# A change to a kernel

A Trainium2 kernel in Tile. Each change is traced through the code before it is run; then its result is given, and at the end why.

## The inputs

From the reference program:

~~~python
D_MODEL = 1024
BATCH = 1
SEQ = 256
DEPTH = 2
HEAD_DIM = 64
N_HEADS = D_MODEL // HEAD_DIM
N_HEADS_A = N_HEADS // 2
N_HEADS_B = N_HEADS - N_HEADS_A
WIDTH_A = N_HEADS_A * HEAD_DIM
WIDTH_B = N_HEADS_B * HEAD_DIM
CHUNK = 128
Q_BLOCK = 128
CONV_WIDTH = 3
CONV_DIM = D_MODEL
D_FF = ((8 * D_MODEL // 3 + 127) // 128) * 128
MACARON_WEIGHT = 0.5
N_SUB = 3
N_EVEN = (DEPTH + 1) // 2
N_ODD = DEPTH // 2
EPS = 1e-6
kernel_name = "hybrid_gmlp_stickbreak_shortconv_macaron_adaln"
_drawn_inputs = setup_inputs
def setup_inputs(seed: int = 0) -> dict:
    key = jax.random.key(seed)
    ks = jax.random.split(key, 18)
    f32 = jnp.float32
    D = D_MODEL
    def nrm(k, shape, fan_in):
        return jax.random.normal(k, shape, f32) * (fan_in ** -0.5)
    return {
        "x": jax.random.normal(ks[0], (BATCH, SEQ, D), f32),
        "c": jax.random.normal(ks[1], (BATCH, D), f32),
        "mod_w": nrm(ks[2], (DEPTH, D, 3 * N_SUB * D), D) * 0.5,
        "mod_b": 0.02 * jax.random.normal(ks[3], (DEPTH, 3 * N_SUB * D), f32),
        "norm_g": 1.0 + 0.02 * jax.random.normal(ks[4], (DEPTH, N_SUB, D), f32),
        "ffn_w_gate": nrm(ks[5], (DEPTH, 2, D, D_FF), D),
        "ffn_w_up": nrm(ks[6], (DEPTH, 2, D, D_FF), D),
        "ffn_w_down": nrm(ks[7], (DEPTH, 2, D_FF, D), D_FF),
        "hy_w_in": nrm(ks[8], (N_EVEN, D, 2 * WIDTH_A + 3 * WIDTH_B), D),
        "hy_w_out": nrm(ks[9], (N_EVEN, WIDTH_A + WIDTH_B, D), WIDTH_A + WIDTH_B),
        "gm_vnorm_g": 1.0 + 0.02 * jax.random.normal(ks[10], (N_EVEN, WIDTH_A), f32),
        "gm_w_s": nrm(ks[11], (N_EVEN, N_HEADS_A, CHUNK, CHUNK), CHUNK),
        "gm_b_s": 1.0 + 0.02 * jax.random.normal(ks[12], (N_EVEN, N_HEADS_A, CHUNK), f32),
        "sc_w_in": nrm(ks[13], (N_ODD, D, 3 * CONV_DIM), D),
        "sc_conv_w": nrm(ks[14], (N_ODD, CONV_WIDTH, CONV_DIM), CONV_WIDTH),
        "sc_w_out": nrm(ks[15], (N_ODD, CONV_DIM, D), CONV_DIM),
        "final_norm_g": 1.0 + 0.02 * jax.random.normal(ks[16], (D,), f32),
    }
def setup_inputs(seed=0):
    import zlib
    import numpy as np
    out = dict(_drawn_inputs(seed))
    spreads = {}
    factors = {'norm_g': 3.909, 'gm_vnorm_g': 8.0, 'gm_b_s': 8.0, 'final_norm_g': 2.86}
    for name, (base, spread) in spreads.items():
        noise = np.random.default_rng([zlib.crc32(name.encode()), seed]).standard_normal(out[name].shape)
        drawn = base * np.exp(spread * noise) if base else spread * noise
        out[name] = __import__('jax').numpy.asarray(drawn.astype(out[name].dtype))
    for name, factor in factors.items():
        out[name] = (out[name] * factor).astype(out[name].dtype)
    return out
~~~

## The kernel

This version passes the check below. Parts that the changes do not touch are left out, as marked.

~~~python
from contextlib import ExitStack
import concourse.bass as bass
import concourse.tile as tile
from concourse import mybir
from concourse._compat import with_exitstack
from concourse.masks import make_identity
F32 = mybir.dt.float32
F32R = mybir.dt.float32r
AF = mybir.ActivationFunctionType
ALU = mybir.AluOpType
AX = mybir.AxisListType
P = 128
D = 1024
S = 256
NC = D // P
D_FF = 2816
NFP = D_FF // 256
HD = 64
EPS = 1e-6
NS = 3
XC = S + 2
RAW = 4
HALF = 8
MRAW = 2
LEAD = 5
WARM = (6, 14, 24)
RK = 4
LOW = 3
SLACK = 200.0
AHEAD = 4
class Pace:
    HOP = 120.0
    def __init__(self):
        self.pe = self.dve = self.act = self.pool = self.dma = 0.0
        self.seen = {}
        self.rings = {}
    @staticmethod
    def span(ap):
        pitch = ap.ap[0][0]
        lo = ap.offset % pitch if pitch else ap.offset
        return ap.tensor.name, lo, lo + 1 + sum(abs(st) * (n - 1) for st, n in ap.ap[1:])
    def after(self, engine, ins, outs):
        t = 0.0
        for aps, reads in ((ins, False), (outs, True)):
            for ap in aps:
                name, lo, hi = self.span(ap)
                for (a, b, write, who), when in self.seen.get(name, {}).items():
                    if (write or reads) and a < hi and lo < b:
                        t = max(t, when if who == engine else when + self.HOP)
        return t
    def op(self, engine, cost, ins, outs):
        end = max(getattr(self, engine), self.after(engine, ins, outs)) + cost
        setattr(self, engine, end)
        for aps, write in ((ins, False), (outs, True)):
            for ap in aps:
                name, lo, hi = self.span(ap)
                self.seen.setdefault(name, {})[(lo, hi, write, engine)] = end
        return end
    def put(self, ap, when):
        name, lo, hi = self.span(ap)
        self.seen.setdefault(name, {})[(lo, hi, True, "")] = when
    def last(self, ap):
        return max(self.seen.get(ap.tensor.name, {"": 0.0}).values())
    def ring(self, key, bufs, ap):
        r = self.rings.setdefault(key, [])
        if len(r) >= bufs:
            self.put(ap, self.last(r[-bufs]))
        r.append(ap)
@with_exitstack
def trunk(ctx: ExitStack, tc: tile.TileContext, x, c, mod_w, cols,
# ... lines 71 to 73 left out
    const = ctx.enter_context(tc.tile_pool(name="const", bufs=1))
    rawp = ctx.enter_context(tc.tile_pool(name="raw", bufs=RAW))
    mrawp = ctx.enter_context(tc.tile_pool(name="mraw", bufs=MRAW))
    hip = ctx.enter_context(tc.tile_pool(name="hi", bufs=HALF))
    lop = ctx.enter_context(tc.tile_pool(name="lo", bufs=HALF))
    work = ctx.enter_context(tc.tile_pool(name="work", bufs=2))
    mix = ctx.enter_context(tc.tile_pool(name="mix", bufs=1))
    psg = ctx.enter_context(tc.tile_pool(name="psg", bufs=4, space=bass.MemoryType.PSUM))
    psd = ctx.enter_context(tc.tile_pool(name="psd", bufs=4, space=bass.MemoryType.PSUM))
    ctx.enter_context(tc.manual_schedule())
    clk = Pace()
    def free(ap):
        n = 1
        for d in ap.shape[1:]:
            n *= d
        return n
    def new(pool, tag, name, bufs, shape=(P, S), dtype=F32):
        t = pool.tile(list(shape), dtype, tag=tag, name=name, bufs=bufs)
        clk.ring((id(pool), tag), bufs, t)
        return t
    def gbank(name):
        return new(psg, "g", name, 4, (P, 512))
    def dbank(name):
        return new(psd, "d", name, 4, (P, 512))
    def mm(out_, lhsT, rhs, start, stop):
        n = free(rhs)
        clk.op("pe", max(109.0, n / 2.4 + 2.4) if rhs.dtype == F32R else max(215.0, n / 0.6), [lhsT, rhs], [out_])
        return nc.tensor.matmul(out=out_, lhsT=lhsT, rhs=rhs, start=start, stop=stop, skip_group_check=True)
    def tp(out_, in_, idn):
        clk.op("pe", 110.0, [in_, idn], [out_])
        nc.tensor.transpose(out=out_, in_=in_, identity=idn)
    state = {"on": False, "filling": False}
    def fill_dve(ins, outs):
        if not state["on"] or state["filling"]:
# ... lines 108 to 110 left out
        while True:
# ... lines 112 to 115 left out
            else:
                break
        state["filling"] = False
    def fill_act(ins, outs):
        if not state["on"] or state["filling"]:
            return
        state["filling"] = True
        t = clk.after("act", ins, outs) + 100
        while can_h() and hi_start() + 950 <= t:
            split_hi()
        state["filling"] = False
    def aps(*xs):
        return [x for x in xs if hasattr(x, "tensor")]
    def tt(out_, a, b, op):
        fill_dve([a, b], [out_])
        nc.vector.tensor_tensor(out=out_, in0=a, in1=b, op=op)
        return clk.op("dve", free(out_) / 0.96 + 70, [a, b], [out_])
    def ts(out_, a, s1, s2, op0, op1=None):
        kw = dict(op1=op1) if op1 is not None else {}
        fill_dve(aps(a, s1, s2), [out_])
        nc.vector.tensor_scalar(out=out_, in0=a, scalar1=s1, scalar2=s2, op0=op0, **kw)
        return clk.op("dve", free(out_) / 1.92 + 75, aps(a, s1, s2), [out_])
    def stt(out_, a, s, b, op0, op1):
        fill_dve(aps(a, s, b), [out_])
        nc.vector.scalar_tensor_tensor(out=out_, in0=a, scalar=s, in1=b, op0=op0, op1=op1)
        return clk.op("dve", free(out_) / 0.96 + 130, aps(a, s, b), [out_])
    def copy_v(out_, in_):
        fill_dve([in_], [out_])
        nc.vector.tensor_copy(out=out_, in_=in_)
        return clk.op("dve", free(out_) / 0.96 + 70, [in_], [out_])
    def dot_v(src, dst, scale, init):
        ins = [src, cond] + aps(scale, init)
        fill_dve(ins, [dst, src])
        nc.vector.tensor_tensor_reduce(out=src, in0=src, in1=cond, scale=scale, scalar=init, op0=ALU.mult,
                                       op1=ALU.add, accum_out=dst)
        return clk.op("dve", free(src) / 0.96 + 130, ins, [dst, src])
    def sum_v(out_, in_):
        fill_dve([in_], [out_])
        nc.vector.tensor_reduce(out=out_, in_=in_, axis=AX.X, op=ALU.add)
        return clk.op("dve", free(in_) / 0.96 + 70, [in_], [out_])
    def act(out_, in_, func, **kw):
        extra = aps(kw.get("bias"), kw.get("scale"), kw.get("accum_out"))
        fill_act([in_] + extra, [out_])
        nc.scalar.activation(out=out_, in_=in_, func=func, **kw)
        return clk.op("act", free(out_) * 0.833 + 92 * (1 + len(extra)), [in_] + extra, [out_])
    def cp(out_, in_):
        fill_act([in_], [out_])
        nc.scalar.copy(out=out_, in_=in_)
        return clk.op("act", free(out_) * 0.833 + 92, [in_], [out_])
    def mul(out_, in_, m):
        fill_act([in_] + aps(m), [out_])
        nc.scalar.mul(out=out_, in_=in_, mul=m)
        return clk.op("act", free(out_) * 0.833 + 185, [in_] + aps(m), [out_])
    def table(name):
        clk.act += 1285.0
        nc.scalar.preload_act_table_set(name)
    def mul_p(out_, a, b):
        nc.gpsimd.tensor_tensor(out=out_, in0=a, in1=b, op=ALU.mult)
        return clk.op("pool", free(out_) * 2.0 + 100, [a, b], [out_])
    def keep_if(t, pattern, cmp, mult=-1):
        nc.gpsimd.affine_select(out=t, in_=t, pattern=pattern, base=0, channel_multiplier=mult, compare_op=cmp,
                                fill=0.0)
        return clk.op("pool", free(t) * 1.0 + 110, [t], [t])
    rows_c = const.tile([8, P], F32, name="rows_c")
    nc.sync.dma_start(out=rows_c, in_=c.rearrange("b (r p) -> (b r) p", p=P))
    xT = const.tile([P, NC, S], F32, name="xT")
    for i in range(2):
        nc.sync.dma_start(out=xT[:, 4 * i:4 * i + 4, :], in_=x[:, 4 * i:4 * i + 4, :])
        clk.put(xT[:, 4 * i:4 * i + 4, :], 3600.0 + 1300 * i)
    G0, FG, CW, VG, MB = 0, 48, 56, 80, 84
    cols_sb = const.tile([P, 228], F32, name="cols_sb")
    nc.sync.dma_start(out=cols_sb, in_=cols)
    clk.put(cols_sb, 5500.0)
    cols_a = cols_sb[:, 0:MB]
    cols_b = cols_sb[:, MB:MB + 144].rearrange("p (l r) -> p l r", l=2)
    clk.put(rows_c, 2300.0)
    clk.dma = 5500.0
    ident = const.tile([P, P], F32, name="ident")
    make_identity(nc, ident)
    ones = const.tile([P, 1], F32, name="ones")
    nc.vector.memset(ones, 1.0)
    eps_t = const.tile([P, 1], F32, name="eps_t")
    nc.vector.memset(eps_t, EPS)
    mean_w = const.tile([P, P], F32, name="mean_w")
    nc.gpsimd.memset(mean_w, 1.0 / D)
    neg1 = const.tile([P, P], F32, name="neg1")
    nc.gpsimd.memset(neg1, -1.0)
    negtri = const.tile([P, P], F32, name="negtri")
    nc.gpsimd.memset(negtri, -1.0)
    keep_if(negtri, [[-1, P]], ALU.is_ge, 1)
    cond = const.tile([P, D], F32, name="cond")
    units = []
    order = []
    raws, ready, raw_free = {}, {}, {}
    his, los, h_done = {}, {}, {}
    used = {}
    q = dict(load=0, h=0, l=0, take=0)
    left = {}
    def add_unit(name, pieces, width=1024):
        units.append((name, pieces))
        left[len(units) - 1] = 2
        return len(units) - 1, width
    def add_halves(*us):
        for half in range(2):
            for u, width in us:
                order.append((u, half, width))
    def colunit(w, c0, name):
        return add_unit(name, [(0, 2048, 8, w[:, c0:c0 + 256].rearrange("(k p) n -> p k n", p=P))])
    def rowunit(w, r0, name):
        return add_unit(name, [(0, 2048, 2, w[r0:r0 + 256, :].rearrange("(k p) n -> p k n", p=P))])
    def load():
        u = q["load"]
        name, pieces = units[u]
        raw = new(rawp, "raw", "w_" + name, RAW, (P, 2048))
        for c0, n, k, src in pieces:
            dst = raw[:, c0:c0 + n]
            nc.sync.dma_start(out=dst if k is None else dst.rearrange("p (k n) -> p k n", k=k), in_=src)
            clk.dma = max(clk.dma, clk.last(raw) if raw.tensor.name in clk.seen else 0.0) + n * 1.42
        raws[u], ready[u] = raw, clk.dma + 2000.0
        clk.put(raw, ready[u])
        q["load"] += 1
    def can_load():
        u = q["load"]
        return u < len(units) and (u < RAW or u - RAW in raw_free)
    slots = {}
    extra = {"on": False, "end": 0, "held": 0}
    def slot():
        busy = {k for j, k in slots.items() if j not in used}
        n = HALF + 2 if extra["on"] and q["h"] < extra["end"] else HALF - extra["held"]
        last = {}
        for j, k in slots.items():
            last[k] = max(last.get(k, 0.0), used.get(j, 0.0))
        free_ = [(last.get(k, 0.0), k) for k in range(n) if k not in busy]
        return min(free_) if free_ else None
    def can_h():
        j = q["h"]
        return j < len(order) and order[j][0] in raws and j - q["l"] < 3 and slot() is not None
    def hi_start():
        j = q["h"]
        return max(clk.act, ready[order[j][0]], slot()[0] + clk.HOP)
    def half_tile(j, name, lo):
        k = slots[j]
        if k < HALF:
            return new(lop if lo else hip, "lo" if lo else "hi", name, HALF, (P, 1024), F32R)
        return new(mix, (("qT", "kT"), ("wsT", "vb"))[k - HALF][lo], name, 1, (P, 1024), F32R)
    def split_hi():
        j = q["h"]
        u, half, width = order[j]
        slots[j] = slot()[1]
        hi = half_tile(j, f"h_{units[u][0]}_{half}", 0)[:, 0:width]
        h_done[j] = cp(hi, raws[u][:, half * width:(half + 1) * width])
        his[j] = hi
        q["h"] += 1
    def can_l():
        return q["l"] < q["h"]
    def lo_start():
        return max(clk.dve, h_done[q["l"]] + clk.HOP)
    def split_lo():
        j = q["l"]
        u, half, width = order[j]
        lo = half_tile(j, f"l_{units[u][0]}_{half}", 1)[:, 0:width]
        tt(lo, raws[u][:, half * width:(half + 1) * width], his[j].bitcast(F32), ALU.subtract)
        los[j] = lo
        left[u] -= 1
        if left[u] == 0:
            raw_free[u] = clk.dve
            del raws[u]
        q["l"] += 1
    def take():
        j = q["take"]
        q["take"] += 1
        while q["l"] <= j:
            while can_load():
                load()
            if can_h() and q["h"] <= j:
                split_hi()
            else:
                split_lo()
        return j, his.pop(j), los.pop(j)
    mod_cols = {}
    mod_units = [(l, v) for l in range(2) for v in range(9) if l or v > 1]
# ... lines 297 to 299 left out
    def mod_load():
        i = mq["load"]
        l, v = mod_units[i // 4]
        part = i % 4
        raw = new(mrawp, "mraw", f"mw{l}{v}{part}", MRAW, (P, 2, D))
        nc.sync.dma_start(out=raw, in_=mod_w[l, v, 2 * part:2 * part + 2].rearrange("c p k -> p c k"))
        clk.dma = max(clk.dma, clk.last(raw) if raw.tensor.name in clk.seen else 0.0) + 2600.0
        mod_loaded.append((raw, clk.dma + 2000.0))
        clk.put(raw, clk.dma + 2000.0)
        mq["load"] += 1
    def can_mod_load():
        return mq["load"] < 4 * len(mod_units) and (mq["load"] < MRAW or (mq["load"] - MRAW) in mraw_free)
    def can_mod():
        return mq["step"] // 2 < len(mod_loaded)
    def mod_ready():
        return mod_loaded[mq["step"] // 2][1]
    def mod_step():
# ... lines 317 to 319 left out
        if chunk == 0:
            mod_cols[(l, v)] = const.tile([P, NC], F32, name=f"mod{l}{v}")
# ... lines 322 to 334 left out
    def mod_g(l, v):
        g = G0 + (l * 3 + v // 3) * 8
        return cols_a[:, g:g + 8]
    def mod_need(l, v):
        while mq["step"] < 8 * (mod_units.index((l, v)) + 1):
            mod_step()
    deferred = []
    def defer(t, fn):
        i = len(deferred)
        while i and deferred[i - 1][0] > t:
            i -= 1
        deferred.insert(i, (t, fn))
    def run_deferred(force=False):
        while deferred and (force or deferred[0][0] <= clk.pe):
            if state["on"] and can_l() and q["l"] - q["take"] < LOW and lo_start() <= clk.dve + SLACK:
                split_lo()
            else:
                deferred.pop(0)[1]()
    def pump(mods=True):
        run_deferred()
# ... lines 355 to 370 left out
    def mm3(o, wh, wl, xh, xl, start):
        mm(o, wh, xh, start, False)
        mm(o, wh, xl, False, False)
        mm(o, wl, xh, False, True)
    def enter(l, sub):
        mod_need(l, 3 * sub + 1)
        hh = new(mix, "hh", f"hh{l}{sub}", 1, (P, NC, XC), F32R)
        hl = new(mix, "hl", f"hl{l}{sub}", 1, (P, NC, XC), F32R)
        sh = mod_cols[(l, 3 * sub)].unsqueeze(2).to_broadcast([P, NC, 2])
        cp(hh[:, :, S:XC], sh)
        tt(hl[:, :, S:XC], sh, hh[:, :, S:XC].bitcast(F32), ALU.subtract)
        state["h"] = (hh, hl)
        state["a"] = mod_cols[(l, 3 * sub + 1)]
    def scaled_hi(dt):
        hh, hl = state["h"]
        a = state["a"][:, dt:dt + 1]
        mul(hh[:, dt, 0:S], xT[:, dt, :], a)
    def scaled_lo(dt):
        hh, hl = state["h"]
        a = state["a"][:, dt:dt + 1]
        stt(hl[:, dt, 0:S], xT[:, dt, :], a, hh[:, dt, 0:S].bitcast(F32), ALU.mult, ALU.subtract)
    def square(k):
        sq = new(work, "sq", f"sq{k}", 2, (P, 2, S))
        act(sq, xT[:, 2 * k:2 * k + 2, :], AF.Square)
        state["sq", k] = sq
    def square_sum(k):
        if k == 1:
            state["acc"] = new(work, "e1", "sqacc", 4, (P, 2, S))
            tt(state["acc"], state["sq", 0], state["sq", 1], ALU.add)
        elif k > 1:
            acc, sq = state["acc"], state["sq", k]
            if k == 2:
                tt(acc, acc, sq, ALU.add)
                tt(acc[:, 0], acc[:, 0], acc[:, 1], ALU.add)
            else:
                tt(sq[:, 0], sq[:, 0], sq[:, 1], ALU.add)
                tt(acc[:, 0], acc[:, 0], sq[:, 0], ALU.add)
    def newton(ms, y0, out_, m, eps=0.0):
        stt(m, ms, eps, y0, ALU.add, ALU.mult)
        stt(m, m, -0.5, y0, ALU.mult, ALU.mult)
        stt(out_, m, 1.5, y0, ALU.add, ALU.mult)
    def rstd(name):
        pr = dbank("pr_" + name)
        o = pr[:, 0:S]
        mm(o, mean_w, state["acc"][:, 0, :], True, True)
        y0 = new(work, "e1", "y0_" + name, 4)
        m = new(work, "e1", "m_" + name, 4)
        r = new(work, "e1", "r_" + name, 4)
        act(y0, o, AF.Ln, bias=eps_t[:, 0:1])
        t = act(y0, y0, AF.Exp, scale=-0.5)
        defer(t, lambda: newton(o, y0, r, m, EPS))
        return r
    def modulate(l, sub, r, dc, t1s):
        hh, hl = state["h"]
        a = mod_cols[(l, 3 * sub + 1)]
        sh = mod_cols[(l, 3 * sub)]
        for d in (dc, dc + 1):
            if d < NC:
                t1s[d] = new(work, "t1", f"t1{l}{sub}{d}", 4)
                stt(t1s[d], xT[:, d, :], a[:, d:d + 1], r, ALU.mult, ALU.mult)
                act(hh[:, d, 0:S], t1s[d], AF.Identity, bias=sh[:, d:d + 1])
        for d in (dc - 2, dc - 1):
            if d >= 0:
                stt(hl[:, d, 0:S], t1s[d], sh[:, d:d + 1], hh[:, d, 0:S].bitcast(F32), ALU.add, ALU.subtract)
    def unfold(ps, r, name):
        col = new(work, "col", "col" + name, 4, (P, 1))
        copy_v(col, ps[:, S:S + 1])
        t = new(work, "t1", "unf" + name, 4)
        tt(t, ps[:, 0:S], r, ALU.mult)
        return t, col
# ... lines 441 to 456 left out
    def proj_entry(name, l, sub):
# ... lines 458 to 470 left out
        return ps, r
    def down_steps(banks, operand, first):
        ah, al = operand()
        for k in range(2):
            j, wh, wl = take()
            for dt in range(NC):
                mm3(banks[dt // 2][:, (dt % 2) * S:(dt % 2 + 1) * S], wh[:, dt * P:(dt + 1) * P],
                    wl[:, dt * P:(dt + 1) * P], ah[:, k, :], al[:, k, :], first and k == 0 and dt % 2 == 0)
                if dt == 3:
                    pump()
                if dt < NC - 1:
                    yield
            used[j] = clk.pe
            pump()
            yield
    def down(banks, ah, al, first):
        for _ in down_steps(banks, lambda: (ah, al), first):
            pass
    def down_last(banks, ah, al, g, hi, lo):
        parts = [take() for _ in range(2)]
        for b in range(4):
            dts = (2 * b, 2 * b + 1)
            def change(dt, b=b):
                stt(xT[:, dt, :], banks[b][:, (dt % 2) * S:(dt % 2 + 1) * S], g[:, dt:dt + 1], xT[:, dt, :],
                    ALU.mult, ALU.add)
# ... lines 496 to 502 left out
            def update(b=b, dts=dts):
                for dt in dts:
                    change(dt, b)
                if lo is None:
                    hi(b)
                    return
                square(b)
                for dt in dts:
                    hi(dt)
            def finish(b=b):
                square_sum(b)
                for dt in (2 * b, 2 * b + 1):
                    lo(dt)
            defer(clk.pe, update)
            if lo is not None:
                defer(clk.pe + 1400, finish)
            if b == 3:
                for part in parts:
                    used[part[0]] = clk.pe
            pump(mods=False)
    def split_act(src, name):
        ah = new(work, "ah", "ah" + name, 4, (P, 2, S), F32R)
        al = new(work, "al", "al" + name, 4, (P, 2, S), F32R)
        t = cp(ah, src)
        defer(t, lambda: tt(al, src, ah.bitcast(F32), ALU.subtract))
        return ah, al
    def ffn_order(l, i, n0):
        wg, wu, wd = ffn_w_gate[l, i], ffn_w_up[l, i], ffn_w_down[l, i]
        for kind, n in ffn_plan(n0):
            if kind == "gu":
                add_halves(colunit(wg, n * 256, f"g{l}{i}_{n}"), colunit(wu, n * 256, f"u{l}{i}_{n}"))
            else:
                add_halves(rowunit(wd, n * 256, f"d{l}{i}_{n}"))
    def ffn_plan(n0):
        done = 0
        for fp in range(n0, NFP):
            yield "gu", fp
            if fp >= max(n0, 1) + 1:
                for _ in range(min(2, fp - 1 - done)):
                    yield "d", done
                    done += 1
        while done < NFP:
            yield "d", done
            done += 1
    def ffn(l, i, nxt, begun=None):
        sub = 2 * i
        n0 = 0 if begun is None else NS
        acts = {}
        def swiglu_act(t, fp, gates, ups, wait=0.0):
            act_t = new(work, "act", "act" + t, 2, (P, 2, S))
            sgs = []
            def silus():
                for j in range(2):
                    sg = new(work, "sg", f"sg{t}_{j}", 2)
                    src, b = gates(j)
                    t_sg = act(sg, src, AF.Silu, bias=b)
                    sgs.append(sg)
                defer(t_sg, muls)
            def muls():
                for j in range(2):
                    src, col = ups(j)
                    if col is None:
                        tt(act_t[:, j, :], src, sgs[j], ALU.mult)
                    else:
                        stt(act_t[:, j, :], src, col, sgs[j], ALU.add, ALU.mult)
                acts[fp] = split_act(act_t, t)
            defer(clk.pe + wait, silus)
        for fp in range(n0):
            swiglu_act(f"{l}{i}_{fp}", fp, lambda j, fp=fp: (begun[2 * fp + j][:, 0:S], 0.0),
                       lambda j, fp=fp: (begun[2 * fp + j][:, S:2 * S], None), 2600.0 * fp)
        banks = None
        for kind, n in ffn_plan(n0):
            t = f"{l}{i}_{n}"
            if kind == "gu" and n == 0:
                ps, r = proj_entry("pe" + t, l, sub)
                table("silu_and_others")
                def gates(j, ps=ps, r=r, t=t):
                    u, col = unfold(ps[0][j], r, f"g{t}{j}")
                    return u, col[:, 0:1]
                def ups(j, ps=ps, r=r, t=t):
                    u, col = unfold(ps[1][j], r, f"u{t}{j}")
                    return u, col[:, 0:1]
                swiglu_act(t, n, gates, ups)
            elif kind == "gu":
                bank = dbank if n == max(n0, 1) else gbank
                pa = [bank(f"pf{t}_{j}") for j in range(2)]
                proj(2, [[(pa[0][:, 0:S], True), (pa[1][:, 0:S], True)],
                         [(pa[0][:, S:2 * S], False), (pa[1][:, S:2 * S], False)]])
                swiglu_act(t, n, lambda j, pa=pa: (pa[j][:, 0:S], 0.0), lambda j, pa=pa: (pa[j][:, S:2 * S], None))
                if n == NFP - 1:
                    defer(clk.pe, lambda: table("natural_log_exp_and_others"))
            else:
                while n not in acts:
                    run_deferred(True)
                if banks is None:
                    banks = [dbank(f"pd{l}{i}_{b}") for b in range(4)]
                if n < NFP - 1:
                    down(banks, *acts[n], n == 0)
                else:
                    run_deferred(True)
                    mod_need(l, 3 * sub + 2)
                    hi, lo = nxt()
                    down_last(banks, *acts[n], mod_cols[(l, 3 * sub + 2)], hi, lo)
    def hybrid_order():
        w_in, w_out = hy_w_in[0], hy_w_out[0]
        def rows4(c0, part, name):
            return add_unit(name, [(0, 2048, 4, w_in[part * 512:(part + 1) * 512, c0:c0 + 512].rearrange(
                "(k p) n -> p k n", p=P))])
        add_halves(colunit(w_in, 1024, "q0"), colunit(w_in, 1536, "k0"))
        add_halves(colunit(w_in, 1280, "q1"))
        add_halves(colunit(w_in, 1792, "k1"))
        for c0, name in ((512, "v"), (2048, "vb")):
            for part in range(2):
                add_halves(rows4(c0, part, f"{name}{part}"))
        for j in range(2):
            add_halves(colunit(w_in, 256 * j, f"uu{j}"))
        for j in (2, 3, 0, 1):
            add_halves(rowunit(w_out, 256 * j, f"ho{j}"))
    def hybrid(nxt):
        hh, hl = state["h"]
        extra["held"] = 1
        ps0, r = proj_entry("peh", 0, 1)
        def proj_t(ps, width):
            outs = [(ps[:, 0:S], True), (ps[:, S:2 * S], False)]
            parts = None
            for k0 in range(0, NC, width):
                parts = proj(1, [outs], S, range(k0, k0 + width), parts)
                yield
        def proj_n(ps):
            for quarter in range(4):
                j, wh, wl = take()
                for k in range(2):
                    kc = quarter * 2 + k
                    for t in range(2):
                        xh = hh[:, kc, t * P:(t + 1) * P]
                        xl = hl[:, kc, t * P:(t + 1) * P]
                        w1 = wh[:, k * 512:(k + 1) * 512]
                        w2 = wl[:, k * 512:(k + 1) * 512]
                        mm(ps[t], xh, w1, kc == 0, False)
                        mm(ps[t], xh, w2, False, False)
                        mm(ps[t], xl, w1, False, kc == 7)
                    if k == 1:
                        used[j] = clk.pe
                    pump()
                    yield
        def run(gen):
            for _ in gen:
                pass
        qT = new(mix, "qT", "qT", 1, (P, 4, S))
        kT = new(mix, "kT", "kT", 1, (P, 4, S))
        def first_qk():
            for j in range(2):
                u, col = unfold(ps0[0][j], r, f"q{j}")
                ts(qT[:, j, :], u, col[:, 0:1], HD ** -0.5, ALU.add, ALU.mult)
                u, col = unfold(ps0[1][j], r, f"k{j}")
                ts(kT[:, j, :], u, col[:, 0:1], None, ALU.add)
        defer(clk.pe + 4000, first_qk)
        psq = dbank("pq1")
        run(proj_t(psq, 4))
        defer(clk.pe, lambda: act(qT[:, 2:4, :], psq.rearrange("p (j s) -> p j s", j=2), AF.Copy,
                                  scale=HD ** -0.5))
        psk = dbank("pk1")
        run(proj_t(psk, 4))
        defer(clk.pe, lambda: cp(kT[:, 2:4, :], psk.rearrange("p (j s) -> p j s", j=2)))
        wsT = new(mix, "wsT", "wsT", 1, (P, 8, P))
        nc.sync.dma_start(out=wsT, in_=gm_w_s)
        keep_if(wsT, [[0, 8], [1, P]], ALU.is_ge)
        bs_bc = mix.tile([P, 4, P], F32, tag="bs_bc", name="bs_bc")
        bsv = gm_b_s[0].rearrange("(j e) t -> e j t", e=2)
        for e in range(2):
            nc.sync.dma_start(out=bs_bc[64 * e:64 * e + 64, :, :], in_=bsv[e:e + 1].to_broadcast([64, 4, P]))
        v = new(hip, "hi", "v", HALF, (P, 2, 512), F32R).bitcast(F32)
        uT = new(lop, "lo", "uT", HALF, (P, 4, S), F32R).bitcast(F32)
        vs = mix.tile([P, 16], F32, tag="vs", name="vs")
        vl = mix.tile([P, 16], F32, tag="vl", name="vl")
        vy = mix.tile([P, 16], F32, tag="vy", name="vy")
        def gelu_v(pv):
            table("gelu_and_others")
            for t in range(2):
                act(v[:, t, :], pv[t], AF.Gelu)
            vq = [new(work, "e1", f"vq{t}", 4, (P, 512)) for t in range(2)]
            for t in range(2):
                act(vq[t], v[:, t, :], AF.Square)
            t_v = clk.act
            table("natural_log_exp_and_others")
            def norm_v():
                for t in range(2):
                    sum_v(vs[:, 8 * t:8 * t + 8], vq[t].rearrange("p (h d) -> p h d", d=HD))
                ts(vs, vs, 1.0 / HD, EPS, ALU.mult, ALU.add)
                act(vl, vs, AF.Ln)
                defer(act(vy, vl, AF.Exp, scale=-0.5), scale_v)
            def scale_v():
                newton(vs, vy, vl, vs)
                for t in range(2):
                    v3 = v[:, t, :].rearrange("p (h d) -> p h d", d=HD)
                    tt(v3, v3, vl[:, 8 * t:8 * t + 8].to_broadcast([P, 8, HD]), ALU.mult)
            defer(t_v, norm_v)
        pv = [dbank(f"pv{t}") for t in range(2)]
        run(proj_n(pv))
        defer(clk.pe, lambda: gelu_v(pv))
        vb = new(mix, "vb", "vb", 1, (P, 2, 512))
        def fills():
            pvb = [dbank(f"pvb{t}") for t in range(2)]
            yield from proj_n(pvb)
            for t in range(2):
                defer(clk.pe, lambda t=t: cp(vb[:, t, :], pvb[t]))
            for j in range(2):
                pu = dbank(f"pu{j}")
                yield from proj_t(pu, 2)
                defer(clk.pe, lambda j=j, pu=pu: cp(uT[:, 2 * j:2 * j + 2, :],
                                                    pu.rearrange("p (j s) -> p j s", j=2)))
        filler = fills()
        def fill(n):
            for _ in range(n):
                next(filler, None)
        zs, ws, pys, yb = {}, {}, {}, []
        def diag(t):
            tv = t[:, 0:256].rearrange("p (b t) -> p b t", b=2)
            keep_if(tv, [[0, 2], [1, P]], ALU.is_gt)
        def scores(h):
            z = gbank(f"z{h}")
            r0 = 64 * (h % 2)
            qs = qT[r0:r0 + 64, h // 2, :]
            ks = kT[r0:r0 + 64, h // 2, :]
            for i, (s, t) in enumerate(((0, 0), (1, 1), (0, 1))):
                mm(z[:, i * P:(i + 1) * P], ks[:, s * P:(s + 1) * P], qs[:, t * P:(t + 1) * P], i == 0, True)
            zz = z[:, 0:384]
            sp = new(work, "e1", f"sp{h}", 4, (P, 384))
            def chain():
                act(sp, zz, AF.Abs)
                act(sp, sp, AF.Exp, scale=-1.0)
                defer(act(sp, sp, AF.Ln, bias=1.0), softplus)
            def softplus():
                stt(sp, zz, 0.0, sp, ALU.max, ALU.add)
                diag(sp)
                zs[h] = (z, sp)
            defer(clk.pe, chain)
        def tails(h):
            while h not in zs:
                run_deferred(True)
            z, sp = zs.pop(h)
            zz = z[:, 0:384]
            mm(zz, negtri, sp, False, False)
            mm(z[:, 256:384], neg1, sp[:, 128:256], False, True)
            w = new(work, "ah", f"w{h}", 4, (P, 384), F32R).bitcast(F32)
            def weights():
                act(w, zz, AF.Exp)
                diag(w)
                ws[h] = w
            defer(clk.pe, weights)
        def values(h):
            while h not in ws:
                run_deferred(True)
            w = ws.pop(h)
            hp, r0 = h // 2, 64 * (h % 2)
            if h % 2 == 0:
                pys[hp] = (dbank if hp < 2 else gbank)(f"py{hp}")
            py = pys[hp]
            for i, (s, t, src) in enumerate(((0, 0, 0), (0, 1, 2), (1, 1, 1))):
                mm(py[r0:r0 + 64, t * P:(t + 1) * P], vb[:, s, h * HD:(h + 1) * HD], w[:, src * P:(src + 1) * P],
                   i == 0, i == 2)
            if h % 2 == 1:
                if hp % 2 == 0:
                    ah = new(work, "ah", f"yh{hp}", 4, (P, 2, S), F32R)
                    al = new(work, "al", f"yl{hp}", 4, (P, 2, S), F32R)
                    yb.append((ah, al))
                ah, al = yb[-1]
                def keep():
                    defer(cp(ah[:, hp % 2, :], py[:, 0:S]), keep_lo)
                def keep_lo():
                    tt(al[:, hp % 2, :], py[:, 0:S], ah[:, hp % 2, :].bitcast(F32), ALU.subtract)
                defer(clk.pe, keep)
        yas = [new(work, "act", f"ya{j}", 2, (P, 2, S)) for j in range(2)]
        def gating(j):
            pg = dbank(f"pg{j}")
            for i in range(2):
                hp = 2 * j + i
                for e in range(2):
                    for n in range(2):
                        h = 2 * hp + e
                        mm(pg[64 * e:64 * e + 64, i * S + n * P:i * S + (n + 1) * P], v[:, n, h * HD:(h + 1) * HD],
                           wsT[:, h, :], i == 0 and n == 0, True)
            def keep():
                for i in range(2):
                    hp = 2 * j + i
                    bb = bs_bc[:, hp, :].unsqueeze(1).to_broadcast([P, 2, P])
                    stt(yas[j][:, i, :].rearrange("p (n t) -> p n t", n=2),
                        pg[:, i * S:(i + 1) * S].rearrange("p (n t) -> p n t", n=2),
                        cols_a[:, VG + hp:VG + hp + 1], bb, ALU.mult, ALU.add)
            defer(clk.pe, keep)
        split_a = {}
        def gelu_u():
            table("gelu_and_others")
            act(uT, uT, AF.Gelu)
            t_u = clk.act
            table("natural_log_exp_and_others")
            def keep():
                for j in range(2):
                    tt(yas[j], yas[j], uT[:, 2 * j:2 * j + 2, :], ALU.mult)
                    split_a[j] = split_act(yas[j], f"ya{j}")
                    used["v"] = clk.dve
            defer(t_u, keep)
        banks = []
        out_b = None
        for i in range(11):
            if i < 8:
                scores(i)
            fill((3, 3, 2, 1, 2, 1, 2, 1, 1, 1, 1)[i])
            if 0 <= i - 2 < 8:
                tails(i - 2)
            if i == 9:
                defer(clk.pe, gelu_u)
            if i in (5, 6):
                gating(i - 5)
            if i >= 7:
                if i == 7:
                    run(filler)
                    run_deferred(True)
                    banks += [dbank(f"pdh_{b}") for b in range(4)]
                    out_b = down_steps(banks, lambda: yb[0], True)
                for _ in range(4):
                    next(out_b, None)
            if 0 <= i - 3 < 8:
                values(i - 3)
        run(out_b)
        run_deferred(True)
        down(banks, *yb[1], False)
        while 1 not in split_a:
            run_deferred(True)
        extra["end"] = len(order)
        down(banks, *split_a[0], False)
        run_deferred(True)
        mod_need(0, 5)
        hi, lo = nxt()
        down_last(banks, *split_a[1], mod_cols[(0, 5)], hi, lo)
    def conv_order():
        w_in, w_out = sc_w_in[0], sc_w_out[0]
        for j in range(4):
            add_halves(colunit(w_in, 1024 + 256 * j, f"cc{j}"), colunit(w_in, 2048 + 256 * j, f"cx{j}"))
            add_halves(colunit(w_in, 256 * j, f"cb{j}"))
            if j >= 1:
                add_halves(rowunit(w_out, 256 * (j - 1), f"co{j - 1}"))
        add_halves(rowunit(w_out, 768, "co3"))
    def conv(nxt):
        banks = None
        acts = {}
        for j in range(4):
            if j == 0:
                pa, r = proj_entry("pec", 1, 1)
                bank = dbank
            else:
                pa = [gbank(f"pc{j}_{i}") for i in range(2)]
                proj(2, [[(pa[0][:, 0:S], True), (pa[1][:, 0:S], True)],
                         [(pa[0][:, S:2 * S], False), (pa[1][:, S:2 * S], False)]])
                bank = gbank
            y = new(work, "act", f"cy{j}", 2, (P, 2, S))
            def gate_c(j=j, pa=pa, y=y):
                cgs = []
                for i in range(2):
                    cg = new(work, "sg", f"cg{j}_{i}", 2)
                    if j == 0:
                        u, col = unfold(pa[0][i], r, f"c{i}")
                        act(cg, u, AF.Identity, bias=col[:, 0:1])
                    else:
                        cp(cg, pa[i][:, 0:S])
                    cgs.append(cg)
                for i in range(2):
                    dt = 2 * j + i
                    p = new(work, "t1", f"cp{j}_{i}", 4, (P, XC))
                    nc.vector.memset(p[:, 0:2], 0.0)
                    clk.op("dve", 70.0, [], [p[:, 0:2]])
                    if j == 0:
                        u, col = unfold(pa[1][i], r, f"x{i}")
                        stt(p[:, 2:S + 2], u, col[:, 0:1], cgs[i], ALU.add, ALU.mult)
                    else:
                        tt(p[:, 2:S + 2], pa[i][:, S:2 * S], cgs[i], ALU.mult)
                    yi = y[:, i, :]
                    def cw(k):
                        return cols_a[:, CW + 8 * k + dt:CW + 8 * k + dt + 1]
                    ts(yi, p[:, 0:S], cw(0), None, ALU.mult)
                    for k in (1, 2):
                        stt(yi, p[:, k:k + S], cw(k), yi, ALU.mult, ALU.add)
            defer(clk.pe + (4000 if j == 0 else 0), gate_c)
            pb = bank(f"pcb{j}")
            proj(1, [[(pb[:, 0:S], True), (pb[:, S:2 * S], False)]])
            def gate_b(j=j, pb=pb, y=y):
                tt(y, y, pb.rearrange("p (i s) -> p i s", i=2), ALU.mult)
                acts[j] = split_act(y, f"c{j}")
            defer(clk.pe, gate_b)
            if j >= 1:
                while j - 1 not in acts:
                    run_deferred(True)
                if banks is None:
                    banks = [dbank(f"pdc_{b}") for b in range(4)]
                down(banks, *acts[j - 1], j == 1)
        run_deferred(True)
        mod_need(1, 5)
        hi, lo = nxt()
        down_last(banks, *acts[3], mod_cols[(1, 5)], hi, lo)
    def begin(l, sub):
        enter(l, sub)
        return scaled_hi, scaled_lo
    def final():
        state["final"] = [new(mix, tag, tag + "_fin", 1, (P, NC, XC)) for tag in ("hh", "hl")]
        return final_hi, None
    def final_hi(b):
        xg, sq = state["final"]
        def gain(dt, on_act):
            col = cols_a[:, FG + dt:FG + dt + 1]
            if on_act:
                mul(xg[:, dt, 0:S], xT[:, dt, :], col)
            else:
                ts(xg[:, dt, 0:S], xT[:, dt, :], col, None, ALU.mult)
        if b == 3:
            for dt in (6, 7):
                act(sq[:, dt, 0:S], xT[:, dt, :], AF.Square)
                gain(dt - 2, False)
            for dt in (6, 7):
                gain(dt, True)
            return
        act(sq[:, 2 * b:2 * b + 2, 0:S], xT[:, 2 * b:2 * b + 2, :], AF.Square)
        if b < 2:
            for dt in (2 * b, 2 * b + 1):
                gain(dt, True)
        if b > 0:
            o = sq[:, 2 * b - 2, 0:S]
            tt(o, o, sq[:, 2 * b - 1, 0:S], ALU.add)
    ncol = NS * 256
    start_units = [add_unit(f"s{dc}", [(i * ncol, ncol, None, w[0, 0, dc * P:(dc + 1) * P, 0:ncol])
# ... lines 932 to 941 left out
    def start_mod(dc):
# ... lines 943 to 945 left out
        elif dc == MRAW:
            parts = [new(mix, tag, f"mws{dc}" + tag, 1, (P, D)) for tag in ("wsT", "vb")]
        else:
            pool, tag = (hip, "hi") if dc % 2 else (lop, "lo")
            parts = [new(pool, tag, f"mws{dc}_{v}", HALF, (P, D), F32R).bitcast(F32) for v in range(2)]
        for v in (1, 0):
            nc.sync.dma_start(out=parts[v], in_=mod_w[0, v, dc])
# ... lines 953 to 960 left out
    table("natural_log_exp_and_others")
    pw = dbank("pt_warm")
    def warm(n):
        for i in range(n):
            tp(pw[:, 0:P], ident, ident)
    ce = const.tile([8, P], F32, name="ce")
    act(ce, rows_c, AF.Exp, scale=-1.0)
    sel = new(hip, "hi", "sel", HALF, (P, 1024), F32R).bitcast(F32)[0:8].rearrange("p (r m) -> p r m", r=8)
    copy_v(sel, ident[0:8, 0:8].unsqueeze(2).to_broadcast([8, 8, P]))
    ts(ce, ce, 1.0, None, ALU.add)
    nc.vector.reciprocal(ce, ce)
    clk.op("dve", 120.0, [ce], [ce])
# ... lines 973 to 992 left out
    y0, m0, r0 = (new(work, "e1", name, 4) for name in ("y0_start", "m_start", "r_start"))
# ... lines 994 to 996 left out
    def prepare(l):
        bv = cols_b[:, l, :].rearrange("p (s v r) -> p s v r", s=3, v=3)
        gv = cols_a[:, G0 + 24 * l:G0 + 24 * l + 24].rearrange("p (s r) -> p s r", s=3)
        lo_s = 1 - l
        stt(bv[:, lo_s:, 1], bv[:, lo_s:, 1], 1.0, gv[:, lo_s:], ALU.add, ALU.mult)
        for sub in (0, 2):
            ts(bv[:, sub, 2], bv[:, sub, 2], 0.5, None, ALU.mult)
    newton(pr, y0, r0, m0, EPS)
    xnT = [mix.tile([P, 4, S], F32, tag=tag, name="xn" + tag) for tag in ("qT", "kT")]
# ... lines 1006 to 1014 left out
    m_sh = const.tile([P, NC], F32, name="mod00")
    m_a = const.tile([P, NC], F32, name="mod01")
    mod_cols[(0, 0)], mod_cols[(0, 1)] = m_sh, m_a
    def start_col(dc, v):
        one = slice(dc, dc + 1)
        if v:
            dot_v(mws[dc][1], m_a[:, one], cols_a[:, G0 + dc:G0 + dc + 1], cols_b[:, 0, 8 + dc:9 + dc])
        else:
            dot_v(mws[dc][0], m_sh[:, one], 1.0, cols_b[:, 0, one])
    def start_h(dc):
        one = slice(dc, dc + 1)
        t1 = new(work, "t1", f"t1s{dc}", 4)
        act(t1, xnT[dc // 4][:, dc % 4, :], AF.Identity, scale=m_a[:, one], bias=m_sh[:, one])
        cp(hh[:, dc, 0:S], t1)
        return t1
# ... lines 1030 to 1080 left out
    xg, sq = state["final"]
# ... lines 1082 to 1090 left out
    fm = const.tile([P, 2], F32, name="fm")
    fy = const.tile([P, 2], F32, name="fy")
    fr = const.tile([P, 2], F32, name="fr")
# ... lines 1094 to 1108 left out
_OUTS = [((1, 256, 1024), 'float32')]
def _laid_out(i):
    import numpy as np
    def rows(*names):
        return [np.reshape(i[n], (-1, P)) for n in names]
# ... lines 1114 to 1123 left out
def kernel(**inputs):
# ... lines 1125 to 1131 left out
    for name, laid in _laid_out({k: _np.asarray(v) for k, v in inputs.items()}).items():
        a = _np.ascontiguousarray(laid)
        arrays[f"in_{name}_dram"] = a
        args.append(nc.dram_tensor(f"in_{name}_dram", a.shape, _mybir.dt.from_np(a.dtype), kind="ExternalInput").ap())
    for i, (shape, dtype) in enumerate(_OUTS):
        dt = _mybir.dt.from_np(_np.dtype(dtype))
        args.append(nc.dram_tensor(f"out_{i}_dram", shape, dt, kind="ExternalOutput").ap())
# ... lines 1139 to 1143 left out
~~~

## The check

Each version is built for the chip and then run in the instruction-level simulator with its race detector on. The run must end, and the outputs must be finite and agree with the reference within bounds. A version can fail by a data race, a semaphore race, a deadlock, NaN or inf, wrong values, a read of memory that it has not written, or a refusal by the build. The simulator fills memory that was never written with NaN and refuses most reads of bytes that still belong to an earlier tile. Tile gives a tile its slot at its first write; tiles of one tag take their slots in the order in which the code first writes them, while other ready work may be reordered; a deadlock over slots is found when the kernel is built. The race detector takes semaphore waits and drains, with what follows from them, as order. Queue order serves between TensorE's matmuls and transposes, except in the row-tile case below; on another engine it does not order a compute instruction's write after an earlier compute instruction's read, whatever the distance. It also counts as data races, when nothing orders them, two engines on one PSUM bank and 32-partition quadrant, reads included; two matmuls from different row tiles of one tiling mode into one bank and quadrant; and two Pool instructions in which different Q7 cores both read or both write the same 16 partitions, the cores being counted from each operand's start partition. A wait on an engine's compute instruction covers its earlier compute instructions. Most reads of SBUF or PSUM bytes last written under another tensor's name are refused, padding included.

## Change 1, to the kernel above

~~~diff
--- before.py
+++ after.py
@@ -198,11 +198,13 @@
     nc.vector.memset(eps_t, EPS)
     mean_w = const.tile([P, P], F32, name="mean_w")
     nc.gpsimd.memset(mean_w, 1.0 / D)
-    neg1 = const.tile([P, P], F32, name="neg1")
-    nc.gpsimd.memset(neg1, -1.0)
-    negtri = const.tile([P, P], F32, name="negtri")
-    nc.gpsimd.memset(negtri, -1.0)
-    keep_if(negtri, [[-1, P]], ALU.is_ge, 1)
+    neg1 = const.tile([P, P], F32R, name="neg1")
+    negtri = const.tile([P, P], F32R, name="negtri")
+    minus = new(lop, "lo", "minus", HALF, (P, 1024), F32R).bitcast(F32)[:, 0:P]
+    nc.gpsimd.memset(minus, -1.0)
+    nc.gpsimd.tensor_copy(out=neg1, in_=minus)
+    keep_if(minus, [[-1, P]], ALU.is_ge, 1)
+    nc.gpsimd.tensor_copy(out=negtri, in_=minus)
     cond = const.tile([P, D], F32, name="cond")
     units = []
     order = []
@@ -650,12 +652,21 @@
                 pass
         qT = new(mix, "qT", "qT", 1, (P, 4, S))
         kT = new(mix, "kT", "kT", 1, (P, 4, S))
+        kT1 = [new(work, "al", f"kT1{k}", 4, (P, 2, S), F32R).bitcast(F32) for k in range(2)]
+        kTs = [[kT[:, 2 * k:2 * k + 2, :] for k in range(2)], kT1]
+        heads = [slice(64 * e, 64 * e + 64) for e in range(2)]
+        for e in range(2):
+            for k in range(2):
+                zeros = kTs[e][k][heads[1 - e]]
+                nc.gpsimd.memset(zeros, 0.0)
+                clk.op("pool", 600.0, [], [zeros])
         def first_qk():
             for j in range(2):
                 u, col = unfold(ps0[0][j], r, f"q{j}")
                 ts(qT[:, j, :], u, col[:, 0:1], HD ** -0.5, ALU.add, ALU.mult)
                 u, col = unfold(ps0[1][j], r, f"k{j}")
-                ts(kT[:, j, :], u, col[:, 0:1], None, ALU.add)
+                for e in range(2):
+                    ts(kTs[e][0][heads[e], j, :], u[heads[e]], col[heads[e], 0:1], None, ALU.add)
         defer(clk.pe + 4000, first_qk)
         psq = dbank("pq1")
         run(proj_t(psq, 4))
@@ -663,7 +674,10 @@
                                   scale=HD ** -0.5))
         psk = dbank("pk1")
         run(proj_t(psk, 4))
-        defer(clk.pe, lambda: cp(kT[:, 2:4, :], psk.rearrange("p (j s) -> p j s", j=2)))
+        def second_k():
+            for e in range(2):
+                cp(kTs[e][1][heads[e]], psk[heads[e]].rearrange("p (j s) -> p j s", j=2))
+        defer(clk.pe, second_k)
         wsT = new(mix, "wsT", "wsT", 1, (P, 8, P))
         nc.sync.dma_start(out=wsT, in_=gm_w_s)
         keep_if(wsT, [[0, 8], [1, P]], ALU.is_ge)
@@ -718,32 +732,38 @@
         zs, ws, pys, yb = {}, {}, {}, []
         def diag(t):
             tv = t[:, 0:256].rearrange("p (b t) -> p b t", b=2)
-            keep_if(tv, [[0, 2], [1, P]], ALU.is_gt)
+            return keep_if(tv, [[0, 2], [1, P]], ALU.is_gt)
         def scores(h):
             z = gbank(f"z{h}")
-            r0 = 64 * (h % 2)
-            qs = qT[r0:r0 + 64, h // 2, :]
-            ks = kT[r0:r0 + 64, h // 2, :]
+            qs = qT[:, h // 2, :]
+            ks = kTs[h % 2][h // 4][:, h // 2 % 2, :]
             for i, (s, t) in enumerate(((0, 0), (1, 1), (0, 1))):
                 mm(z[:, i * P:(i + 1) * P], ks[:, s * P:(s + 1) * P], qs[:, t * P:(t + 1) * P], i == 0, True)
             zz = z[:, 0:384]
-            sp = new(work, "e1", f"sp{h}", 4, (P, 384))
+            sl = new(work, "e1", f"sp{h}", 4, (P, 384), F32R)
+            sp = sl.bitcast(F32)
             def chain():
                 act(sp, zz, AF.Abs)
                 act(sp, sp, AF.Exp, scale=-1.0)
                 defer(act(sp, sp, AF.Ln, bias=1.0), softplus)
             def softplus():
                 stt(sp, zz, 0.0, sp, ALU.max, ALU.add)
-                diag(sp)
-                zs[h] = (z, sp)
+                defer(diag(sp), halves)
+            def halves():
+                sh = new(work, "sq", f"sh{h}", 2, (P, 384), F32R)
+                def rest():
+                    tt(sl, sp, sh.bitcast(F32), ALU.subtract)
+                    zs[h] = (z, sh, sl)
+                defer(cp(sh, sp), rest)
             defer(clk.pe, chain)
         def tails(h):
             while h not in zs:
                 run_deferred(True)
-            z, sp = zs.pop(h)
+            z, sh, sl = zs.pop(h)
             zz = z[:, 0:384]
-            mm(zz, negtri, sp, False, False)
-            mm(z[:, 256:384], neg1, sp[:, 128:256], False, True)
+            for part in (sh, sl):
+                mm(zz, negtri, part, False, False)
+                mm(z[:, 256:384], neg1, part[:, 128:256], False, part is sl)
             w = new(work, "ah", f"w{h}", 4, (P, 384), F32R).bitcast(F32)
             def weights():
                 act(w, zz, AF.Exp)
@@ -754,12 +774,12 @@
             while h not in ws:
                 run_deferred(True)
             w = ws.pop(h)
-            hp, r0 = h // 2, 64 * (h % 2)
+            hp, c0 = h // 2, S * (h % 2)
             if h % 2 == 0:
                 pys[hp] = (dbank if hp < 2 else gbank)(f"py{hp}")
             py = pys[hp]
             for i, (s, t, src) in enumerate(((0, 0, 0), (0, 1, 2), (1, 1, 1))):
-                mm(py[r0:r0 + 64, t * P:(t + 1) * P], vb[:, s, h * HD:(h + 1) * HD], w[:, src * P:(src + 1) * P],
+                mm(py[:, c0 + t * P:c0 + (t + 1) * P], vb[:, s, hp * P:(hp + 1) * P], w[:, src * P:(src + 1) * P],
                    i == 0, i == 2)
             if h % 2 == 1:
                 if hp % 2 == 0:
@@ -768,9 +788,13 @@
                     yb.append((ah, al))
                 ah, al = yb[-1]
                 def keep():
-                    defer(cp(ah[:, hp % 2, :], py[:, 0:S]), keep_lo)
+                    for e in range(2):
+                        t_h = cp(ah[heads[e], hp % 2, :], py[heads[e], e * S:(e + 1) * S])
+                    defer(t_h, keep_lo)
                 def keep_lo():
-                    tt(al[:, hp % 2, :], py[:, 0:S], ah[:, hp % 2, :].bitcast(F32), ALU.subtract)
+                    for e in range(2):
+                        tt(al[heads[e], hp % 2, :], py[heads[e], e * S:(e + 1) * S],
+                           ah[heads[e], hp % 2, :].bitcast(F32), ALU.subtract)
                 defer(clk.pe, keep)
         yas = [new(work, "act", f"ya{j}", 2, (P, 2, S)) for j in range(2)]
         def gating(j):
@@ -804,26 +828,30 @@
             defer(t_u, keep)
         banks = []
         out_b = None
+        def beside(n):
+            if out_b is None:
+                fill(n)
+            else:
+                for _ in range(3 * n):
+                    next(out_b, None)
         for i in range(11):
+            if i == 8:
+                run(filler)
+                run_deferred(True)
+                banks += [dbank(f"pdh_{b}") for b in range(4)]
+                out_b = down_steps(banks, lambda: yb[0], True)
+            if 0 <= i - 3 < 8:
+                values(i - 3)
+            if i in (5, 6):
+                gating(i - 5)
             if i < 8:
                 scores(i)
-            fill((3, 3, 2, 1, 2, 1, 2, 1, 1, 1, 1)[i])
+            if i == 9:
+                defer(clk.pe, gelu_u)
+            beside(1)
             if 0 <= i - 2 < 8:
                 tails(i - 2)
-            if i == 9:
-                defer(clk.pe, gelu_u)
-            if i in (5, 6):
-                gating(i - 5)
-            if i >= 7:
-                if i == 7:
-                    run(filler)
-                    run_deferred(True)
-                    banks += [dbank(f"pdh_{b}") for b in range(4)]
-                    out_b = down_steps(banks, lambda: yb[0], True)
-                for _ in range(4):
-                    next(out_b, None)
-            if 0 <= i - 3 < 8:
-                values(i - 3)
+            beside(1)
         run(out_b)
         run_deferred(True)
         down(banks, *yb[1], False)
~~~

### Trace

1. The diff in order, no judgement yet.
   - Constants: `neg1` and `negtri` become F32R, filled by Pool copies from `minus`, a new tile on tag "lo".
   - `kT1`: two tiles on tag "al". `kTs[e][k]` pairs `kT` (even heads) with `kT1` (odd heads). Four Pool memsets zero the opposite 64 partitions.
   - `first_qk` and `second_k` write 64-partition halves.
   - `scores` contracts 128 partitions. `sp` is a view of the F32R tile `sl` ("e1"), and `sh` is new on tag "sq", 2 bufs.
   - `tails` makes two passes (`sh`, `sl`) into the z bank.
   - `values` writes all 128 rows, at column `c0 = S * (h % 2)`. `keep` and `keep_lo` read by head half.
   - Main loop: `values(i-3)` moves to the top, the `fill(...)` tuple becomes two `beside(1)` calls, and the out projection starts at i == 8.

2. Constants. `minus` is memset, copied to `neg1`, masked in place, then copied to `negtri`. All of it is SBUF on Pool, so legal, and -1.0 and 0.0 are exact in any rounding. Each byte of `minus[:, 0:P]` is written before it is read. This closes.

3. Are any rows of the padded keys unwritten? For e=0 the memsets cover `kT[64:128]`, both halves; for e=1 they cover `kT1[k][0:64]`. Data for e=0 goes to rows 0-63 and for e=1 to rows 64-127, with k=0 from `first_qk` and k=1 from `second_k`. Head 5: `kTs[1][1][:, 0, :]`, q from `qT[:, 2, :]`. Rows 0-63 multiply by zero, and rows 64-127 are head 5. Head 0 uses `kTs[0][0][:, 0, :]`. The indices agree.

4. Slots on "al": `kT1` takes two, `yl0` and `yl2` take two, and the later `ya` splits need the `kT1` slots. Their last reader is `scores(7)`, emitted at i=7, before `gelu_u` is deferred at i=9. No cycle.

5. z bank bits. `scores` has start only on i == 0, so columns 128 and 256 find clear bits and overwrite. `tails` then adds four matmuls with start False, in queue order on TensorE. By the Trainium skill's PSUM page a matmul without `first_mm` accumulates where the bit is set, and the `scores` matmuls have set the bits of their columns, so softplus values add onto intact scores. The decomposition `sh + sl` is sound: `sl` is written in place from `sp - sh` at identical addresses.

6. Can `sh` with 2 bufs lock? `sh(i)` reuses the slot of `sh(i-2)`, read by `tails(i-2)`. A forced `run_deferred(True)` inside `tails` could emit `halves(i)` first. ScalarE would then wait for a TensorE matmul whose inputs `sh(i-2)` and `sl(i-2)` are emitted earlier, since the deferred list is sorted by time. Nothing waits back.

7. `values` in the new form. h even writes columns 0-255 and h odd 256-511, which is 2048 bytes, one bank. For h odd, i == 0 with start clears the bits of the even half too, but that group is finished and its data stays. For each h, t=1 first overwrites (bit clear) and then accumulates. `keep` reads `py[heads[e], e*S:(e+1)*S]`, which is head 2hp+e. Correct, provided that `vb` holds values.

8. Who writes `vb` before the first `values`? Its only writer after `vb = new(mix, "vb", "vb", 1, (P, 2, 512))` is inside `fills()`:
   `yield from proj_n(pvb)` followed by `defer(clk.pe, lambda t=t: cp(vb[:, t, :], pvb[t]))`.
   `proj_n` loops `for quarter in range(4)`, `for k in range(2)`, with `pump()` and `yield` inside the k loop: 8 yields. So the copies are deferred only in the ninth `next(filler)`, and that same call goes on into `proj_t`.

9. Steps in the version before: the tuple gives 3, 3, 2, 1 for i = 0..3. After i=2 there are 8, and at i=3 the ninth defers the copies. `values(0)` stands at the end of i=3, after `tails(1)`. The ninth call goes through `proj`, whose lines are left out. The old order thus has the ninth step before `values(0)`, which fits a passing kernel.

10. Steps in the new version. `out_b` is None until i=8, so `beside(1)` is `fill(1)`.
    - i=0: 2 steps in total. i=1: 4. i=2: 6; `tails(0)` is issued between the two.
    - i=3: `values(i - 3)` is the first thing done, with 6 steps taken, quarter 3 of the vb projection not begun.
    - i=4: `values(1)` comes with 8 steps taken. The copies are still not deferred.
    - i=4, first `beside`: ninth step, and the copies are queued.
    - i=5: `values(2)` is the first one that can follow a write of `vb`.
    - i=7: 16 steps, and the filler has made its last yield.

11. Does a forced flush at `values(0)` help? `while h not in ws: run_deferred(True)` executes what is in `deferred`, at most with some `split_lo` calls between, and the two `cp(vb...)` calls are not in the list until step 9. No line in `values` waits for `vb`. The matmul `mm(py[...], vb[:, s, hp * P:(hp + 1) * P], w[...])` for heads 0 and 1 is therefore traced before any write of tile `vb`. Dependencies follow trace order, so the later copy becomes a write after this read, and no wait brings the copy forward.

12. What lies in those bytes? Tag "vb" was used earlier by `start_mod` (`mws{dc}vb`), and possibly by halves from `half_tile`. The read meets another tile's bytes under the name `vb`, or a tile with no slot yet. Either way it reads memory that the tile has not written.

13. The remaining places. Loop tail: i=8 runs the filler, flushes, opens `pdh` banks and starts `out_b`. `yb[0]` is complete, since `values(3)` was at i=6. Steps then go 6, 12, 18 against 16, with `run(out_b)` finishing harmlessly. "ah" at i=9..10 holds yh0, yh2, w6 and w7, four slots, and the `ya` splits follow releases.

14. Weighing. The padded keys, split softplus, PSUM bits and slots close. The loop reordering does not: `values(0)` and `values(1)` use `vb` before the ninth filler step, on every schedule, since the order is fixed by the Python trace. The forecast is a read of unwritten or foreign memory at head 0. A less likely face of the same fault is a build stop on a tile read before it has a slot.

Verdict before the run: it reads memory that it has not written, or goes out of bounds (chance of passing: 4 in 100).

### Result

The version deadlocked.

~~~text
DeadlockException: Deadlock detected!
Tile w7_3419 (needed by I-3439, InstActivation from kernel.py::159) is waiting for a slot of tag 'ah' of pool 'work' (bufs=4); all of that tag's slots are held by ahya0_3432, ahya1_3436, yh0_3103, yh2_3363.
Tile w_u01_1_3483 (needed by I-3484, InstDMACopy from kernel.py::234) is waiting for a slot of tag 'raw' of pool 'raw' (bufs=4); all of that tag's slots are held by w_g01_0_3077, w_g01_1_3320, w_ho1_3071, w_u01_0_3194.
If the tiles on a line above must be live at the same time, raise bufs= for their tag or give some of them another tag.
  line 1167, in kernel: with _tile.TileContext(nc) as tc:
~~~

## Trying a fix

The message says `w7` (I-3439) waits for tag `ah` (bufs=4), held by `ahya0`, `ahya1`, `yh0` and `yh2`. At i == 9 the changed loop defers `gelu_u` before `tails(7)`, so both `split_act` copies come before `w7`. `yh0` needs 16 `out_b` steps. Only 12 precede i == 10, where `values(7)`, needing `w7`, stands before the rest on TensorE, so the wait closes a cycle. The `raw` line likely follows from it. The moved `gelu_u` sets it off; deferring it after `tails(7)` puts `w7` first without another buffer. The same reordering also starves `vb`, as steps 8 to 11 hold: six filler steps precede `values(0)`, and the ninth queues its copies. Three steps before the loop supply nine, and a flush emits the copies.

~~~diff
--- before.py
+++ after.py
@@ -835,5 +835,8 @@
                 for _ in range(3 * n):
                     next(out_b, None)
+        fill(3)
         for i in range(11):
+            if i == 3:
+                run_deferred(True)
             if i == 8:
                 run(filler)
@@ -847,9 +850,9 @@
             if i < 8:
                 scores(i)
-            if i == 9:
-                defer(clk.pe, gelu_u)
             beside(1)
             if 0 <= i - 2 < 8:
                 tails(i - 2)
+            if i == 9:
+                defer(clk.pe, gelu_u)
             beside(1)
         run(out_b)
~~~

Equal deferred times keep insertion order, so `w7` precedes `gelu_u`. With `yh0` and `yh2` held, `w7` and `ahya0` fit; `ahya1` can wait for `values(7)`, which no longer depends on it. Nine filler steps and the flush put both `vb` copies before `values(0)`. The remaining risk is the shifted order of splits and of `sh` on its two slots: a flush could place a copy ahead of its releasing matmul. That seems unlikely, since `tails(0)` precedes the flush. Chance of passing: 77 in 100.

The patched version was refused by the build.

~~~text
DOES NOT COMPILE: [INTERNAL_ERROR] [NCC_INLA001] Unhandled exception with message: === BIR verification failed ===
Reason: Instruction output is consumed by FP32r matmult I-3060 but is not rounded to FP32r
Instruction: I-2987
Opcode: Activation
Instruction Source: (Activation: I-2987)Source Kernel "kernel:"File "kernel.py",line 159
Output index: 0
Argument AP:
Access Pattern: [[384,128],[1,384]]
Offset: 0
Memory Location: {sp0_2975}@SB<0,154368>(128x1536)#Internal DebugInfo: <sp0_2975||[128, 384]>
[cut]
~~~

### A second try, on top of the first

The run shows the first patch removed the deadlock: the build now gets past scheduling, and a fault it hid shows. Matmul I-3060 reads `sp0_2975` as FP32r, but Activation I-2987 writes those bytes without rounding. In `scores`, `sl` is the F32R tile and `sp = sl.bitcast(F32)` its plain view; `chain` and `softplus` write the view before `rest` writes `sl` in place. The verifier wants these writers rounded, so step 5's in-place form is refused. The message is cut, but `sp1` to `sp7` share the lines. Rounding `sp` itself would lose the low half, so `sl` needs its own tile. `sh`, `neg1` and `negtri` have only F32R writers. `sl` fits tag `e1`, as `sp` is released once `rest` has read it; tag `al` is full.

~~~diff
--- before.py
+++ after.py
@@ -741,6 +741,5 @@
                 mm(z[:, i * P:(i + 1) * P], ks[:, s * P:(s + 1) * P], qs[:, t * P:(t + 1) * P], i == 0, True)
             zz = z[:, 0:384]
-            sl = new(work, "e1", f"sp{h}", 4, (P, 384), F32R)
-            sp = sl.bitcast(F32)
+            sp = new(work, "e1", f"sp{h}", 4, (P, 384))
             def chain():
                 act(sp, zz, AF.Abs)
@@ -753,4 +752,5 @@
                 sh = new(work, "sq", f"sh{h}", 2, (P, 384), F32R)
                 def rest():
+                    sl = new(work, "e1", f"sl{h}", 4, (P, 384), F32R)
                     tt(sl, sp, sh.bitcast(F32), ALU.subtract)
                     zs[h] = (z, sh, sl)
~~~

Each `sl` tile is now written only by the F32R subtraction, and `sp` feeds no matmul, so the verifier has no unrounded writer there. Tag `e1` must hold at most `sl(i-2)`, `sl(i-1)`, `sp(i)` and either `sl(i)` or `sp(i-1)`: four of four, at no extra space. The risk is the tight count beside `vq0` and `vq1`, whose release by `norm_v` is deferred earlier, or a race that the refused build had not yet reached. Chance of passing: 77 in 100.

The patched version passed the check.

The run confirms that the check accepts slot order, rounding and `vb` together; it was not run on a chip. For the check the patch cures both refusals. No run tested the `vb` edits alone, and the flush may add more order than needed. Three filler steps leave the head loop, and i=7 has none. "tag `al` is full" is false: the first `kT1` tile is last read by `scores(3)`, before `yl0` is written, and the second by `scores(7)`, before `yl2` is written, so `kT1` and the `yl` tiles hold two of its four slots in the head loop. Whether `sl` would fit in the other two was not tried.

## Why change 1 failed

By the check text, a slot goes out at first write, in the code's order. Two things protected these lines before the change: `gelu_u` was deferred after `tails(7)`, and four steps at each of i=7 to 10 ended `out_b` before `values(7)`.

The second refusal has another rule, printed in the verifier's message: an output that an FP32r matmul consumes must be rounded to FP32r. A bitcast leaves the memory location the same, so writes through the plain view count. The earlier `sp` was F32 throughout.

On a chip. The build stops while the instructions are being ordered, so no program exists and nothing reaches a chip.

The trace in hindsight. Step 13 went wrong: "ah" "holds yh0, yh2, w6 and w7, four slots, and the `ya` splits follow releases". It took w7 to be written before the splits, though `defer(clk.pe, gelu_u)` had moved ahead of `tails(7)`. The exact order comes from the modelled clock, but the hazard could be read from the code. The same step had "6, 12, 18 against 16" and never placed `values(7)` between 12 and 16, where yh0 is still in use.

Step 4 did its accounting for "al" only. Step 14 repeated that the slots close and forecast the `vb` read, though slot deadlocks are found at build.

Step 5 called the decomposition sound because `sl` is written in place. The arithmetic holds, but the step did not ask which dtype the earlier writers of that tile had, and the build refused it. Step 14 carried this on with "split softplus".

Steps 8 to 11 recount correctly. No run reached that fault: the deadlock came first, and the patched version has 3+2+2+2 steps before `values(0)`, with a flush at i == 3.

To carry over. When a reorder moves a tile's first write, or moves a matmul ahead of others that release slots, list each shared tag's tiles by first write. Check that the tile still waiting can get at least one slot whose last reader does not stand behind that tile's own consumer. When a matmul operand becomes F32R, check the dtype of each write to its tile, those through a bitcast included.
